# A change to a kernel

A Trainium2 kernel in Tile. Each change is traced through the code before it is run; then its result is given, and at the end why.

## The inputs

From the reference program:

~~~python
D_MODEL = 1024
BATCH = 1
SEQ = 512
DEPTH = 2
GRID_W = 64
CTX_LEN = 256
N_EVEN = (DEPTH + 1) // 2
N_ODD = DEPTH // 2
HEAD_DIM = 64
ATTN_HEADS = (D_MODEL // 2) // HEAD_DIM
ATTN_KV_HEADS = ATTN_HEADS // 4
ATTN_GROUP = ATTN_HEADS // ATTN_KV_HEADS
WINDOW = 128
ATTN_BLOCK = 128
ROPE_BASE = 10000.0
HGRN_EXPAND = 128
HGRN_WIDTH = D_MODEL // 2
HGRN_HEADS = HGRN_WIDTH // HGRN_EXPAND
HGRN_DK = HGRN_EXPAND
HGRN_DV = HGRN_EXPAND
CHUNK = 64
RET_HEADS = 4
RET_DK = D_MODEL // RET_HEADS
RET_DV = 2 * RET_DK
RET_BASE = 10000.0
FFN_HIDDEN = -(-8 * D_MODEL // (3 * 256)) * 256
A_Q = ATTN_HEADS * HEAD_DIM
A_KV = ATTN_KV_HEADS * HEAD_DIM
EVEN_PARTS = (('a_q', A_Q), ('a_k', A_KV), ('a_v', A_KV), ('b_q', HGRN_WIDTH), ('b_ff', HGRN_WIDTH),
              ('b_fb', HGRN_WIDTH), ('b_i', HGRN_WIDTH), ('b_g', HGRN_WIDTH))
EVEN_IN = A_Q + 2 * A_KV + 5 * HGRN_WIDTH
EVEN_OUT = A_Q + HGRN_HEADS * HGRN_DV
ODD_OUT = RET_HEADS * RET_DV
EPS = 1e-6
DEPTH_2 = 1
def setup_inputs(seed=0):
    out = dict(first_inputs(seed))
    for name, value in second_inputs(seed + 1).items():
        if name != "x":
            out[name + "_2"] = value
    return out
def setup_inputs(seed=0):
    import zlib
    import numpy as np
    out = dict(_drawn_inputs(seed))
    spreads = {}
    factors = {'norm_g': 4.55,
     'attn_qk_norm_g': 8.0,
     'attn_sink': 8.0,
     'hgrn_out_norm_g': 8.0,
     'hgrn_lb': 8.0,
     'norm_w_2': 7.304,
     'ada_b_2': 8.0,
     'a_log_2': 2.966,
     'dn_norm_w_2': 8.0,
     'final_norm_w_2': 2.786}
    for name, (base, spread) in spreads.items():
        noise = np.random.default_rng([zlib.crc32(name.encode()), seed]).standard_normal(out[name].shape)
        drawn = base * np.exp(spread * noise) if base else spread * noise
        out[name] = jnp.asarray(drawn.astype(out[name].dtype))
    for name, factor in factors.items():
        out[name] = (out[name] * factor).astype(out[name].dtype)
    return out
~~~

## The kernel

This version passes the check below. Parts that the changes do not touch are left out, as marked.

~~~python
import math
from contextlib import ExitStack
import numpy as np
import concourse.bass as bass
import concourse.tile as tile
from concourse import mybir
F32 = mybir.dt.float32
F32R = mybir.dt.float32r
BF16 = mybir.dt.bfloat16
U8 = mybir.dt.uint8
AF = mybir.ActivationFunctionType
ALU = mybir.AluOpType
AX = mybir.AxisListType
PSUM = bass.MemoryType.PSUM
P = 128
D = 1024
KT = 8
LAT = 512
CTX = 256
TOK = LAT + CTX
EPS = 1e-6
NEG = -1.0e30
FFN = 2816
class Group:
    def __init__(self, i):
        self.i, self.c0, self.m = i, i * LAT, CTX if i else LAT
# ... lines 27 to 35 left out
    def __init__(self, g, i, c0=0, m=None):
        self.g, self.i, self.c0, self.m = g, i, c0, m or g.m
# ... lines 38 to 44 left out
class Core:
    def __init__(self, ctx, tc, a):
        self.ctx, self.tc, self.nc, self.a = ctx, tc, tc.nc, a
        self.n = 0
        self.bg = []
# ... lines 50 to 52 left out
        self.cp = ctx.enter_context(tc.tile_pool(name="cp", bufs=1, reuse_waits="tile"))
# ... lines 54 to 58 left out
    def weights(self, stack, NR, NW, first=0, split=0):
# ... lines 60 to 66 left out
    def wt(self, kind, shape, dt=F32):
        bufs = self.wbufs[kind]
        self.wi[kind] = (self.wi.get(kind, -1) + 1) % len(bufs)
        pool, tag = bufs[self.wi[kind]]
        return self.T(pool, shape, tag, dt)
    def silu(self, out, x):
        self.silus.append(self.nc.scalar.activation(out, x, AF.Silu).ins.name)
    def norm_pool(self, stack):
        self.np = stack.enter_context(self.tc.tile_pool(name=self.nm("np"), bufs=1, reuse_waits="tile"))
    def norm_banks(self, stack):
        self.nps = stack.enter_context(self.tc.tile_pool(name=self.nm("nps"), bufs=1, space=PSUM, side="right", reuse_waits="tile"))
# ... lines 78 to 84 left out
    def T(self, pool, shape, tag, dt=F32, bufs=None):
        return pool.tile(shape, dt, tag=tag, name=self.nm(tag), bufs=bufs)
    def feat(self, pool, g, tag):
        one = lambda t: Tiles(self.T(pool, [P, 6, g.m], tag + t, F32R), self.T(pool, [P, 2, g.m], tag + t + "2", F32R))
# ... lines 89 to 100 left out
    def wsplit(self, rv):
        H = self.wt("wh", [P, 1024], F32R)
        L = self.wt("wl", [P, 1024], F32R)
        self.nc.scalar.activation(H, rv, AF.Copy)
        self.nc.gpsimd.tensor_tensor(L, rv, f32(H), ALU.subtract)
        return H, L
    def wcols(self, w, c0, engs=None):
        r = self.wt("wr", [P, 2048])
        rv = r.rearrange("p (k c) -> p k c", k=KT)
# ... lines 110 to 129 left out
    def gemm2(self, pss, ws, part, between=None):
        for k in range(KT):
            if between and k == 4:
                between(last)
            for ps, (wH, wL) in zip(pss, ws):
                last = self.mm3(ps[:, part.c], wH[:, k, :], wL[:, k, :], *part.split(k), k == 0, k == KT - 1)
    def split(self, src, H, L, eng=None):
        self.nc.scalar.activation(H, src, AF.Copy)
        (eng or self.nc.gpsimd).tensor_tensor(L, src, f32(H), ALU.subtract)
    def sigm(self, out, x):
        a = self.nc.scalar.activation
        a(out, x, AF.Exp, scale=-1.0)
        a(out, out, AF.Ln, bias=1.0)
        a(out, out, AF.Exp, scale=-1.0)
    def vgemm(self, pt, g, i, w, cs):
        ts = slice((i % 4) * P, (i % 4 + 1) * P)
        for k in range(KT):
            H, L = w[k // 4]
            c = slice((k % 4) * 256, (k % 4) * 256 + 256)
            self.mm3(pt[:, cs], g.H[:, k, ts], g.L[:, k, ts], H[:, c], L[:, c], k == 0, k == KT - 1)
    def wrows(self, w, c0):
        r = self.wt("wr", [P, 2048])
        self.nc.sync.dma_start(r.rearrange("p (k c) -> p k c", k=KT), w[:, c0:c0 + 256].rearrange("(k p) c -> p k c", p=P))
        return [self.wsplit(r[:, j * 1024:(j + 1) * 1024]) for j in range(2)]
    def setup(self):
# ... lines 155 to 162 left out
        self.mb = self.T(cp, [P, 120], "mb")
        self.cv = self.T(cp, [P, 96], "cv")
        self.modT = [self.T(cp, [P, 48, 2], f"modT{i}") for i in range(2)]
        self.adaT = self.T(cp, [P, 24, 2], "adaT")
        self.cond = self.T(cp, [P, KT, 32], "cond")
        nc.vector.memset(self.cond, 0.0)
    def flip(self, ps, src, n, dst):
        pt = self.T(ps, [P, 512], "sm")
        self.nc.tensor.transpose(pt[:, :n], src[:n], self.ident[:n, :n])
        self.nc.vector.tensor_copy(dst, pt[:, :n])
    def conditions(self, ps, pp):
# ... lines 174 to 179 left out
        self.silu(self.cond[:, :, 0:3], self.pT[:, 0:24].rearrange("p (i k) -> p k i", i=3))
    def params(self, ps, pp):
# ... lines 182 to 186 left out
        row = 0
        for ap in (a["norm_g"].rearrange("l n (r p) -> (l n r) p", p=P),
                   a["norm_w_2"].rearrange("l (r p) -> (l r) p", p=P),
                   a["hgrn_lb"].rearrange("l (r p) -> (l r) p", p=P),
                   a["hgrn_out_norm_g"], a["dn_norm_w_2"]):
            n = ap.shape[0]
            nc.sync.dma_start(r1[row:row + n, :], ap)
            row += n
        r3 = self.T(pp, [96, P], "r3")
        nc.sync.dma_start(r3, a["conv_w_2"].rearrange("l t (r p) -> (l t r) p", p=P))
        for src, n, dst in ((r1, 50, self.pT[:, 24:74]), (r2, 120, self.mb), (r3, 96, self.cv)):
            self.flip(ps, src, n, dst)
    def matvec(self, ps, sb, i0, w, c0, ncol, bias, dst, tag="mv"):
        nc, cond = self.nc, self.cond
        nj = ncol // 512
# ... lines 202 to 227 stand in the diff
        per = 2048 // m
        sel = self.T(sb, [P, 2, 32], "msel")
        nc.gpsimd.memset(sel, 0.0)
        acc = self.T(sb, [P, 2048], "macc")[:, :n * m].rearrange("p (i m) -> p i m", i=n)
        for i in range(n):
            nc.gpsimd.memset(sel[:, i, i:i + 1], 1.0)
        for k0 in range(0, KT, per):
            r = self.wt("wr", [P, per, m])
            self.load(r, w[k0 * P:(k0 + per) * P, c0:c0 + m].rearrange("(k p) c -> p k c", p=P))
            for k in range(per):
                for i in range(n):
                    c = self.cond[:, k0 + k, i0 + i:i0 + i + 1]
                    if k0 + k == 0:
                        self.behind(nc.vector.tensor_scalar(acc[:, i, :], r[:, k, :], c, None, ALU.mult).ins, self.norm_end)
                    else:
                        nc.vector.scalar_tensor_tensor(acc[:, i, :], r[:, k, :], c, acc[:, i, :], ALU.mult, ALU.add)
            yield
        yield
        rows = self.T(sb, [P, 512], "mrow")
        pt = self.T(ps, [P, 512], tag)
        for i in range(n):
            for j in range(nj):
                nc.tensor.matmul(pt[32 * j:32 * j + 32, :], sel[:, i, :], acc[:, i, j * 512:(j + 1) * 512], start=i == 0,
                                 stop=i == n - 1, skip_group_check=True)
        nc.vector.tensor_copy(rows[:32 * nj], pt[:32 * nj])
        self.mv_out(ps, rows, nj, 0, n, bias, dst, tag)
    def mv_out(self, ps, rows, nj, i0, n, bias, dst, tag):
        np_ = 32 * nj
        pt = self.T(ps, [P, 512], tag)
        for b in range(4):
            self.nc.tensor.transpose(pt[:, b * np_:(b + 1) * np_], rows[:np_, b * P:(b + 1) * P], self.ident[:np_, :np_])
        pv = pt[:, :4 * np_].rearrange("p (b j i) -> p j b i", b=4, j=nj)[:, :, :, i0:i0 + n]
        bv = bias.rearrange("p (j b) -> p j b", b=4).unsqueeze(3).to_broadcast([P, nj, 4, n])
        self.nc.vector.tensor_tensor(dst.rearrange("p (j b) i -> p j b i", b=4), pv, bv, ALU.add)
    def tick(self, n=1):
        while n > 0 and self.bg:
            try:
                next(self.bg[0])
                n -= 1
            except StopIteration:
                self.bg.pop(0)
    def later(self, n, f, *args):
        at = self.tc.cur_priority
        self.tc.cur_priority = at + n
        f(*args)
        self.tc.cur_priority = at
    def affine(self, g, mod, shift, scale, i):
        A = self.T(self.np, [P, KT], "nA", bufs=4)
        self.nc.vector.scalar_tensor_tensor(A, mod[:, scale * 8:scale * 8 + 8, i], 1.0, g, ALU.add, ALU.mult)
        return A, mod[:, shift * 8:shift * 8 + 8, i]
    def rstd(self, out, ps, inv):
        nc = self.nc
        n = out.shape[0]
        nc.scalar.activation(out, ps, AF.Ln, scale=inv, bias=self.eps[:n])
# ... lines 282 to 285 left out
    def norm_stats(self, part, ps=None, after=None, psum=False):
        nc, sb, m = self.nc, self.np, part.m
        acc = self.T(sb, [P, CTX if part.i else LAT], f"nacc{part.i}")[:, :m]
        for k in range(KT):
            if k == 0:
                nc.scalar.activation(acc, part.x(k), AF.Square)
            else:
                sq = (self.T(self.nps, [P, 512], "nt", bufs=2) if psum else self.T(sb, [P, LAT], "nsq", bufs=2))[:, :m]
                nc.scalar.activation(sq, part.x(k), AF.Square)
                nc.vector.tensor_tensor(acc, acc, sq, ALU.add)
        pool, tag = ps or (self.nps, "nr")
        r = self.T(pool, [P, 512], tag)[:, :m]
        ins = nc.tensor.matmul(r, self.ones, acc, start=True, stop=True).ins
# ... lines 299 to 304 left out
        A, S = mod
# ... lines 306 to 320 left out
    def norm(self, part, mod, ps=None, after=None, psum=False):
# ... lines 322 to 327 left out
    def ffn(self, ps, sb, groups, gates, w_in, w_out, ticks, pre, parts, between, hook):
        nc = self.nc
        two = len(groups) == 2
        def wdown(c):
            r = self.wt("wr", [P, 2048])
            rv = r.rearrange("p (k c) -> p k c", k=2)
# ... lines 334 to 344 left out
        whole = [Part(g, 0) for g in groups]
        every = [(m_, p) for m_ in range(KT) for p in whole]
        last = FFN // 256 - 1
        before = None
        for c in range(last + 1):
            side = lambda i: self.tick(1 if 0 < c < ticks[1] and i < ticks[0] else 0)
# ... lines 351 to 397 left out
            before, old = hid, before
# ... lines 399 to 428 left out
def even_consts():
# ... lines 430 to 434 left out
    rows = np.arange(P) % 32
# ... lines 436 to 452 left out
class Even(Core):
    def even_setup(self, cp, sh):
# ... lines 455 to 460 left out
        self.scan = self.T(sh, [P, 2, TOK], "scan", BF16)
# ... lines 462 to 464 left out
        self.hmask = self.T(sh, [P, 2, LAT], "hmask", U8)
        hm = self.T(sh, [P, 2, P], "hcm")
# ... lines 467 to 472 left out
        self.qkg = self.T(cp, [P, 2], "qkg")
        for h in range(2):
            nc.sync.dma_start(self.qkg[h * 64:(h + 1) * 64, :], a["attn_qk_norm_g"][0].rearrange("i d -> d i"))
        nc.vector.tensor_scalar(self.qkg[:, 0:1], self.qkg[:, 0:1], 0.125, None, ALU.mult)
        lbr = self.pT[:, 64:72]
        self.lb = self.T(cp, [P, 3, 4], "lb")
        mx = self.T(cp, [P, 4], "lbm")
        e = self.T(cp, [P, 2, 4], "lbe")
        nc.vector.tensor_tensor(mx, lbr[:, 0:4], lbr[:, 4:8], ALU.max)
        for i in range(2):
            nc.vector.tensor_tensor(e[:, i, :], lbr[:, 4 * i:4 * i + 4], mx, ALU.subtract)
        nc.scalar.activation(e, e, AF.Exp)
        nc.vector.tensor_tensor(mx, e[:, 0, :], e[:, 1, :], ALU.add)
        nc.vector.reciprocal(mx, mx)
        lb = self.lb
        nc.vector.tensor_tensor(lb[:, 0, :], e[:, 0, :], mx, ALU.mult)
        nc.vector.tensor_scalar(lb[:, 1, :], lb[:, 0, :], -1.0, 1.0, ALU.mult, ALU.add)
        nc.vector.tensor_scalar(lb[:, 2, :], lb[:, 0, :], 1.0, None, ALU.subtract)
    def mask_setup(self, cp):
        nc, a = self.nc, self.a
        with self.tc.tile_pool(name="mskt", bufs=1, reuse_waits="tile") as pp:
# ... lines 494 to 499 left out
    def qk_norm(self, ps, sb, pl, pc, gain, out):
        nc = self.nc
        raw = self.T(sb, [P, TOK], "qraw")
        sq = self.T(sb, [P, TOK], "qsq")
        for c0, m, pt in ((0, LAT, pl), (LAT, CTX, pc)):
            cs = slice(c0, c0 + m)
            nc.scalar.activation(raw[:, cs], pt[:, :m], AF.Copy)
            nc.scalar.activation(sq[:, cs], pt[:, :m], AF.Square)
            st = self.T(ps, [P, 512], "sm")
            nc.tensor.matmul(st[:, :m], self.bones, sq[:, cs], start=True, stop=True)
            self.rstd(sq[:, cs], st[:, :m], 1.0 / 64)
            dst = out[:, cs] if c0 else raw[:, cs]
            nc.vector.scalar_tensor_tensor(dst, raw[:, cs], gain, sq[:, cs], ALU.mult, ALU.mult)
        rt = self.T(ps, [P, 512], "sm")
        nc.tensor.matmul(rt, self.rot, raw[:, :LAT], start=True, stop=True)
        nc.vector.tensor_tensor(sq[:, :LAT], rt, self.rope[:, 1, :], ALU.mult)
        nc.gpsimd.tensor_tensor(raw[:, :LAT], raw[:, :LAT], self.rope[:, 0, :], ALU.mult)
        nc.vector.tensor_tensor(out[:, :LAT], raw[:, :LAT], sq[:, :LAT], ALU.add)
    def attend(self, ps, sb, q, k, vt, t, i, yq):
        nc = self.nc
        lat = i < 4
        js = [j for j in (i - 1, i, i + 1) if 0 <= j < 4] if lat else []
        n = len(js) * P
# ... lines 523 to 535 stand in the diff
                    nc.tensor.matmul(s[:, n - P:n], self.identb, self.maskb[:, P:2 * P], start=False, stop=True)
# ... lines 537 to 543 stand in the diff
            tt(mx, mx, m2, ALU.max)
        tt(mx, mx, sink, ALU.max)
        nc.vector.tensor_scalar(nm, mx, -1.0, None, ALU.mult)
        Pt = self.T(sb, [P, 10, P], "aP", bufs=2)
# ... lines 548 to 554 stand in the diff
                                     AF.Exp, bias=nm[:, kc], accum_out=s2[:, kc])
        tt(m2, sink, nm, ALU.add)
        nc.scalar.activation(m2, m2, AF.Exp)
        tt(s1, s1, m2, ALU.add)
        if lat:
            tt(s1, s1, s2, ALU.add)
        nc.vector.reciprocal(s1, s1)
        PT = self.T(sb, [P, 10, P], "aPT")
        for b0 in range(0, 2 * nb, 4):
            m = min(4, 2 * nb - b0)
            tp = self.T(ps, [P, 512], "sm")
            for b in range(m):
                nc.tensor.transpose(tp[:, b * P:(b + 1) * P], Pt[:, b0 + b, :], self.ident)
            tv = tp[:, :m * P].rearrange("p (b c) -> p b c", c=P)
# ... lines 569 to 573 left out
        for kv, rs in enumerate(kvs):
            for b, j in enumerate([4, 5] + js):
                nc.tensor.matmul(po[:, rs], PT[:, kv * nb + b, :], vt[:, j, rs], start=(b == 0), stop=(b == nb - 1))
# ... lines 577 to 579 left out
        nc.scalar.activation(yq[:, qs], po[:, P:2 * P], AF.Copy)
    def hgrn_dir(self, sb, d, h, pl, pc):
        nc = self.nc
        s = self.T(sb, [P, TOK], "hs", bufs=3)
        nc.scalar.activation(s[:, :LAT], pl, AF.Exp, scale=-1.0)
        nc.scalar.activation(s[:, LAT:], pc[:, :CTX], AF.Exp, scale=-1.0)
        nc.scalar.activation(s, s, AF.Ln, bias=1.0)
        nc.scalar.activation(s, s, AF.Exp, scale=-1.0)
        cum = self.T(sb, [P, TOK], f"hc{d}")
        nc.scalar.activation(cum, s, AF.Ln, scale=self.lb[:, 1, h:h + 1], bias=self.lb[:, 0, h:h + 1])
        nc.gpsimd.tensor_scalar(s, s, self.lb[:, 2, h:h + 1], self.lb[:, 1, h:h + 1], ALU.mult, ALU.add)
        c = cum if d == 0 else cum[:, TOK - 1::-1]
        nc.vector.tensor_tensor_scan(c, self.scan[:, d, :] if d == 0 else self.scan[:, 1, TOK - 1::-1], c, 0.0, ALU.mult, ALU.add)
        return s, cum
    def hgrn_part(self, ps, sb, d, q, k, cum, c0, m):
# ... lines 595 to 597 left out
        cs = slice(c0, c0 + m)
        c3 = cum[:, cs].rearrange("p (n c) -> p n c", c=P)
        h3 = cum[:, cs].rearrange("p (n c) -> p n c", c=64)
        r, last, mid = (32, 127, 63) if d == 0 else (31, 0, 64)
# ... lines 602 to 606 left out
        nc.scalar.activation(aN[:, :nt].unsqueeze(2), c3[:, :, last:last + 1], AF.Exp)
# ... lines 608 to 617 left out
        hk, hq = (slice(0, 64), slice(64, P)) if d == 0 else (slice(64, P), slice(0, 64))
# ... lines 619 to 636 left out
        st = self.T(ps, [P, 512], "sm")
        s3 = st.rearrange("p (j t) -> p j t", t=P)
        o3 = self.hsT[d].rearrange("p (j t) -> p j t", t=P)
        m3 = self.hmask[:, d, :].rearrange("p (j t) -> p j t", t=P)
        for j in range(nt):
            for b in range(4):
                rows = slice(32 * b, 32 * b + 32)
                n = b // 2
                tr = slice(n * 64 + (32 if d == 0 and b % 2 == 1 else 0), n * 64 + (32 if d == 1 and b % 2 == 0 else 64))
                kc = slice(j * P + 32 * b, j * P + 32 * b + 32)
                nc.tensor.matmul(s3[rows, j, tr], ke[:, kc], qe[:, j * P + tr.start:j * P + tr.stop], start=True, stop=True,
                                 skip_group_check=True)
                if n == d:
                    nc.tensor.matmul(s3[rows, j, hq], x[:, kc], x3[:, j, hq], start=True, stop=True, skip_group_check=True)
        for b in range(4):
            rows = slice(32 * b, 32 * b + 32)
            tr = slice(32 * b, P) if d == 0 else slice(0, 32 * b + 32)
            nc.vector.copy_predicated(o3[rows, :nt, tr], m3[rows, :nt, tr], s3[rows, :nt, tr])
        return aN, qi, kt
    def hgrn_head(self, ps, pso, sb, h, q, g, kc, S, v, yq):
        nc = self.nc
        for c0, m in ((LAT, CTX), (0, LAT)):
            nt = m // P
            prep = [self.hgrn_part(ps, sb, d, q, *kc[d], c0, m) for d in range(2)]
            o = self.T(pso, [P, 512], "ho")
            t0 = c0 // P
            for d in range(2):
                for j in range(nt):
                    js = slice(j * P, (j + 1) * P)
                    nc.tensor.matmul(o[:, js], v[:, t0 + j, h * P:(h + 1) * P], self.hsT[d][:, js],
                                     start=(d == 0 and j == 0), stop=False, skip_group_check=True)
            dS = [self.T(ps, [P, 512], "sm") for _ in range(2)]
            for step in range(nt):
                for d in range(2):
                    aN, qi, kt = prep[d]
                    n = step if d == 0 else nt - 1 - step
                    ns = slice(n * P, (n + 1) * P)
                    ds = dS[d][:, ns]
                    if S[d] is not None:
                        nc.tensor.matmul(o[:, ns], S[d], qi[:, ns], start=False, stop=(step == nt - 1 and d == 1),
                                         skip_group_check=True)
                    if c0 == 0 and step == nt - 1:
# ... lines 679 to 681 left out
                    if S[d] is None:
                        nc.vector.tensor_copy(s2, ds)
                    else:
                        nc.vector.scalar_tensor_tensor(s2, S[d], aN[:, n:n + 1], ds, ALU.mult, ALU.add)
                    S[d] = s2
            cs = slice(c0, c0 + m)
# ... lines 688 to 693 left out
            nc.vector.scalar_tensor_tensor(r[:, :m], o[:, :m], self.pT[:, 72:73], r[:, :m], ALU.mult, ALU.mult)
            nc.gpsimd.tensor_tensor(yq[:, cs], r[:, :m], g[:, cs], ALU.mult)
    def even_mixer(self, groups, ydram, side, mid, out):
        nc, tc, a = self.nc, self.tc, self.a
        w = a["even_w_in"][0]
        PARTS = ((0, LAT), (LAT, CTX))
        with tc.tile_pool(name="ev", bufs=1, reuse_waits="tile") as sb, tc.tile_pool(name="evmm", bufs=2, space=PSUM, reuse_waits="tile") as pm, \
                tc.tile_pool(name="evsm", bufs=5, space=PSUM, reuse_waits="tile") as ps, tc.tile_pool(name="evo", bufs=1, space=PSUM, reuse_waits="tile") as pso, ExitStack() as hst:
            sh = hst.enter_context(tc.tile_pool(name="evh", bufs=1, side="right", reuse_waits="tile"))
            self.even_setup(sb, sh)
            self.hsT = []
            for d in range(2):
                t = self.T(sh, [P, LAT], f"hsT{d}")
# ... lines 707 to 715 stand in the diff
                return out
            def pair(c0, c1):
                r = self.wt("wr", [P, 2048])
                rv = r.rearrange("p (j k c) -> p j k c", j=2, k=KT)
                for j, c in enumerate((c0, c1)):
                    nc.sync.dma_start(rv[:, j], w[:, c:c + P].rearrange("(k p) c -> p k c", p=P))
                out = []
                for j in range(2):
                    H, L = self.wsplit(r[:, j * 1024:(j + 1) * 1024])
                    out.append((H.rearrange("p (k c) -> p k c", k=KT), L.rearrange("p (k c) -> p k c", k=KT)))
# ... lines 726 to 738 stand in the diff
            nc.scalar.activation(vr[:, LAT:], pc[:, :CTX], AF.Copy)
            vt = self.T(sb, [P, 6, P], "avt")
            for b0, m in ((0, 4), (4, 2)):
                tp = self.T(ps, [P, 512], "sm")
                for b in range(m):
                    nc.tensor.transpose(tp[:, b * P:(b + 1) * P], vr[:, (b0 + b) * P:(b0 + b + 1) * P], self.ident)
                nc.vector.tensor_copy(vt[:, b0:b0 + m, :], tp[:, :m * P].rearrange("p (b c) -> p b c", c=P))
            v = self.T(sh, [P, 6, 512], "hv")
            for half in range(2):
                ws = self.wrows(w, 2304 + half * 256)
                for i in range(6):
                    pt = self.T(pm, [P, 512], "mm")
                    self.vgemm(pt, groups[i // 4], i, ws, slice(0, 256))
                    nc.vector.tensor_copy(v[:, i, half * 256:(half + 1) * 256], pt[:, :256])
            side(ps, sb)
            for hd in range(4):
                wf, wb = pair(1280 + hd * P, 1792 + hd * P)
                wq, wg = pair(768 + hd * P, 2816 + hd * P)
                kc = []
                for d, wt in ((0, wf), (1, wb)):
# ... lines 759 to 770 stand in the diff
                if hd < 3:
# ... lines 772 to 788 stand in the diff
                ys.append(yq)
                if hd < 3:
                    nc.sync.dma_start(ydram[:, hd, :], yq)
            self.tick(99)
            out(pm, sb, ys)
    def even_out_a(self, pm, groups, pools, gates, ydram, ys):
        nc, w = self.nc, self.a["even_w_out"][0]
        parts = []
        for g, pool, tag in zip(groups, pools, "hc"):
            parts.append([self.T(pool, [P, 6, g.m], tag + t, F32R) for t in "HL"]
                         + [[self.T(pool, [P, 2, g.m], tag + t + "2") for t in "HL"]])
        for k in range(6):
            for g, (yH, yL, stage) in zip(groups, parts):
                yr = stage[k // 2 % 2][:, k % 2, :]
                nc.sync.dma_start(yr, ydram[:, k, g.c0:g.c0 + g.m])
                self.split(yr, yH[:, k, :], yL[:, k, :], nc.vector)
        for u in range(4):
            c = slice(u * 256, (u + 1) * 256)
            r = self.wt("wr", [P, 2048])
            rv = r.rearrange("p (k c) -> p k c", k=KT)
            for kv in range(2):
                nc.sync.dma_start(rv[kv * 64:(kv + 1) * 64, 0:3, :],
                                  w[kv * 256:kv * 256 + 192, c].rearrange("(k p) c -> p k c", p=64))
            nc.sync.dma_start(rv[:, 3:6, :], w[512:896, c].rearrange("(k p) c -> p k c", p=P))
            for j in range(2):
                m_ = u * 2 + j
                H = self.wt("wh", [P, KT, P], F32R)[:, :6]
                L = self.wt("wl", [P, KT, P], F32R)[:, :6]
                self.split(rv[:, 0:6, j * P:(j + 1) * P], H, L)
                for g, gate, (yH, yL, _) in zip(groups, gates, parts):
# ... lines 819 to 821 left out
        self.last = []
        for g, pool, tag in zip(groups, pools, "hc"):
            last = [self.T(pool, [P, 2, g.m], tag + t + "2", F32R) for t in "HL"]
            for k, y in zip((1, 0), ys):
                self.split(y[:, g.c0:g.c0 + g.m], last[0][:, k, :], last[1][:, k, :], nc.vector)
            self.last.append(last)
    def even_out_b(self, ps, groups, gates, hook):
        nc, w = self.nc, self.a["even_w_out"][0]
        r = self.wt("wr", [P, 2048])
        rv = r.rearrange("p (k c) -> p k c", k=2)
        for kv in range(2):
            nc.sync.dma_start(rv[kv * 64:(kv + 1) * 64, 0, :], w[kv * 256 + 192:kv * 256 + 256, :])
        nc.sync.dma_start(rv[:, 1, :], w[896:1024, :])
        ws = [self.wsplit(rv[:, j, :]) for j in range(2)]
        for g, gate, (yH, yL) in zip(groups, gates, self.last):
            for m_ in range(KT):
                ms = slice(m_ * P, (m_ + 1) * P)
# ... lines 839 to 867 left out
class Odd(Even):
    def odd_mixer(self, groups, gate, pre, between, done, tail, hook):
        nc, tc, a = self.nc, self.tc, self.a
        w, wo = a["odd_w_in"][0], a["odd_w_out"][0]
        lat, cx = groups
        with tc.tile_pool(name="od", bufs=1, reuse_waits="tile") as sb, tc.tile_pool(name="odmm", bufs=2, space=PSUM, reuse_waits="tile") as pm, \
                tc.tile_pool(name="odsm", bufs=2, space=PSUM, reuse_waits="tile") as ps, ExitStack() as st, ExitStack() as sto:
# ... lines 875 to 896 left out
            def project(hd, ys, halves=False):
                for u in range(2):
                    r = self.wt("wr", [P, 2048])
                    rv = r.rearrange("p (k c) -> p k c", k=4)
# ... lines 901 to 924 left out
            for hd in range(4):
# ... lines 926 to 930 left out
                else:
                    done()
                    sb2 = st.enter_context(tc.tile_pool(name="od2", bufs=1, reuse_waits="tile"))
# ... lines 934 to 952 left out
                for s in range(6):
                    st = self.T(ps, [P, 512], "sm")
# ... lines 955 to 966 left out
                acc = self.T(sb2, [P, LAT], "racc")
# ... lines 968 to 1007 left out
class Second(Odd):
    def gemm_store(self, pm, sb, wt, g, dst, func, scale=1.0, dil=1):
# ... lines 1010 to 1035 left out
        H = self.T(sb, [P, KT, 16], "bwH", F32R)
        L = self.T(sb, [P, KT, 16], "bwL", F32R)
# ... lines 1038 to 1056 left out
        sm = lambda tag: self.T(sb, [P, 4, 8], tag)
# ... lines 1058 to 1105 left out
    def delta_prep(self, ps, sb, hd, cd):
# ... lines 1107 to 1109 left out
        for i in (1, 0):
# ... lines 1111 to 1114 left out
            st = self.T(ps, [P, 512], "sm")
# ... lines 1116 to 1121 left out
        row = lambda m: m.unsqueeze(1).to_broadcast([P, 4, P])
# ... lines 1123 to 1141 left out
        for b in range(2):
            st = self.T(ps, [P, 512], "sm")
# ... lines 1144 to 1191 left out
    def delta_merge(self, ps, sb, i, h, td):
        nc = self.nc
        c3 = lambda t: t.rearrange("p (c t) -> p c t", c=4)
        row = lambda m: m.unsqueeze(1).to_broadcast([P, 4, P])
# ... lines 1196 to 1214 left out
        for step, mask in ((0, self.l1), (1, self.l2)):
            lm = t2()
            nc.vector.tensor_tensor(lm, Lm, row(mask), ALU.mult)
            X = t2()
# ... lines 1219 to 1228 left out
        S = [None] * len(heads)
# ... lines 1230 to 1254 left out
    def delta(self, pm, ps, sb, cd, bad, yd, fill):
# ... lines 1256 to 1260 left out
        for grp in range(2):
# ... lines 1262 to 1269 left out
            for i in range(4):
# ... lines 1271 to 1273 left out
                st = self.T(ps, [P, 512], "sm")
# ... lines 1275 to 1280 left out
    def dilated_tile(self, ps, sb, gi, q, k, vT, o, lse):
# ... lines 1282 to 1288 left out
        def copy(dst, src):
            if gi:
                n = 4 * gi * gi
                dst, src = dst.rearrange("p (i c) -> p c i", c=n), src.rearrange("p b (c i) -> p (b c) i", c=n // 4)
            else:
                dst = c3(dst)
            nc.scalar.activation(dst, src, AF.Copy)
        vt = self.T(sb, [P, 4, P], "vt", bufs=2)
# ... lines 1297 to 1301 left out
        for e in range(2):
            rs = slice(e * 64, e * 64 + 64)
            cur = self.T(ps, [P, 512], "sm")
            prev = self.T(ps, [P, 512], "sm") if gi == 0 else None
            nc.tensor.matmul(cur, self.identb, cur_mask.unsqueeze(1).to_broadcast([P, 4, P]), start=True, stop=False,
                             skip_group_check=True)
# ... lines 1308 to 1310 left out
            if gi == 0:
                nc.tensor.matmul(prev[:, P:], self.identb, self.maskb[:, 0:P].unsqueeze(1).to_broadcast([P, 3, P]),
                                 start=True, stop=False, skip_group_check=True)
                for b in range(1, 4):
                    bs = slice(b * P, (b + 1) * P)
                    nc.tensor.matmul(prev[:, bs], q[rs, bs], k[rs, (b - 1) * P:b * P], start=False, stop=(b == 3),
                                     skip_group_check=True)
            mx = self.T(sb, [P, 3, 4], "dmx", bufs=2)
# ... lines 1319 to 1391 left out
    def second(self, g, xp_close, out, A):
# ... lines 1393 to 1398 left out
        with tc.tile_pool(name="s0", bufs=1, reuse_waits="tile") as sb, tc.tile_pool(name="s0ps", bufs=2, space=PSUM, reuse_waits="tile") as ps:
# ... lines 1400 to 1406 left out
        with tc.tile_pool(name="s1o", bufs=1, reuse_waits="tile") as so, mm, \
                tc.tile_pool(name="s1sm", bufs=5, space=PSUM, reuse_waits="tile") as ps, ExitStack() as es:
# ... lines 1409 to 1423 left out
            with tc.tile_pool(name="s0c", bufs=1, reuse_waits="tile") as sb:
# ... lines 1425 to 1430 left out
            with tc.tile_pool(name="s2d", bufs=1, reuse_waits="tile") as sd:
# ... lines 1432 to 1449 left out
    def proj_a(self, pm, sb, yad, zad, gad, gbd, yb, G, B):
# ... lines 1451 to 1471 left out
        for u in range(4):
            wb = self.wproj_b(u, 0)
            for j in range(2):
# ... lines 1475 to 1480 left out
                nc.gpsimd.tensor_tensor(g, g, t, ALU.add)
    def proj_b(self, pm, sb, yb, G, B, mH, mL):
        nc = self.nc
        al = slice(None)
        for u in range(4):
            wb = self.wproj_b(u, 1)
            for j in range(2):
# ... lines 1488 to 1492 left out
                nc.vector.tensor_tensor(t, t, G[al, m_, al], ALU.add)
                self.split(t, mH[:, m_, :], mL[:, m_, :], nc.vector)
    def final(self, pm, mH, mL, xd, out):
        nc, tc, a = self.nc, self.tc, self.a
        w = a["w_out_2"][0]
        with tc.tile_pool(name="f", bufs=1, reuse_waits="tile") as sb:
# ... lines 1499 to 1510 left out
            for nh in range(4):
                ns = slice(nh * 256, (nh + 1) * 256)
                ws = self.wrows(w, nh * 256)
                for i in range(4):
# ... lines 1515 to 1517 left out
                    self.vgemm(po, g, i, ws, slice(0, 256))
                    t = self.T(sb, [P, 256], "ft", bufs=2)
                    nc.vector.tensor_tensor(t, po[:, :256], gt[:, ns], ALU.mult)
                    nc.vector.tensor_tensor(x[:, i, ns], x[:, i, ns], t, ALU.add)
                    nc.scalar.activation(t, x[:, i, ns], AF.Square, accum_out=ss[:, i, nh:nh + 1])
                    if nh == 3:
                        r1 = self.T(sb, [P, 1], "fr", bufs=2)
                        nc.vector.tensor_reduce(r1, ss[:, i, :], AX.X, ALU.add)
                        self.rstd(r1, r1, 1.0 / D)
                        for q in range(2):
                            qs = slice(q * 512, (q + 1) * 512)
                            nc.vector.scalar_tensor_tensor(x[:, i, qs], x[:, i, qs], r1, fw[:, qs], ALU.mult, ALU.mult)
                            nc.sync.dma_start(out[0, i * P:(i + 1) * P, qs], x[:, i, qs])
class Kernel(Second):
    def run(self, out):
        nc, tc, a = self.nc, self.tc, self.a
        self.setup()
        self.dp = self.ctx.enter_context(tc.tile_pool(name="dr", bufs=1, space=bass.MemoryType.DRAM))
        lat, cx = groups = [Group(0), Group(1)]
        norm_g = lambda l, n: self.pT[:, 24 + 16 * l + 8 * n:32 + 16 * l + 8 * n]
        mod0, mod1 = self.modT
        def gates(mod, chunk):
# ... lines 1540 to 1550 stand in the diff
            return (stack.enter_context(tc.tile_pool(name=name + "p", bufs=1, space=PSUM, reuse_waits="tile")),
                    stack.enter_context(tc.tile_pool(name=name, bufs=1, reuse_waits="tile")))
        xld = self.T(self.dp, [P, KT, LAT], "xld")
        xcd = self.T(self.dp, [P, KT, CTX], "xcd")
        yd = self.T(self.dp, [P, 6, TOK], "yd")
        hc = ExitStack()
        hcp = hc.enter_context(tc.tile_pool(name="hc", bufs=1, reuse_waits="tile"))
        lat.H, lat.L = self.feat(self.hp, lat, "h")
        cx.H, cx.L = self.feat(hcp, cx, "c")
        with tc.tile_pool(name="x0", bufs=1, reuse_waits="tile") as xp, tc.tile_pool(name="n0", bufs=1, reuse_waits="tile") as sb, \
                tc.tile_pool(name="n0ps", bufs=3, space=PSUM, reuse_waits="tile") as ps, ExitStack() as st:
            self.norm_pool(st)
            self.weights(st, 4, 0, 2)
            lat.x = self.T(xp, [P, KT, LAT], "xl")
            cx.x = self.T(xp, [P, KT, CTX], "xc")
            self.conditions(ps, sb)
# ... lines 1567 to 1573 stand in the diff
            nc.sync.dma_start(xld, lat.x)
            nc.sync.dma_start(xcd, cx.x)
            tc.cur_priority = at
            with self.exp_table():
                parts = [Part(g, g.i) for g in groups]
                rs = [self.norm_stats(p, (ps, "sm")) for p in parts]
                for p, r, mod in zip(parts, rs, mods(0, 0)):
                    self.norm_apply(p, r, mod, False)
            self.mask_setup(self.cp)
        xs, xcs, nb = ExitStack(), ExitStack(), ExitStack()
        def load_x():
            for g, st, xd in ((lat, xs, xld), (cx, xcs, xcd)):
                pool = st.enter_context(tc.tile_pool(name=f"x{g.i}", bufs=1, side="right", reuse_waits="tile"))
                g.x = self.T(pool, [P, KT, g.m], "x")
            for u in range(0, KT, 2):
                for g, xd in ((lat, xld), (cx, xcd)):
# ... lines 1590 to 1596 stand in the diff
        mod = mods(0, 1)
        def first(part, mod, table):
            lat.H, lat.L = self.feat(self.hp, lat, "h")
            if table:
                with self.exp_table():
                    self.norm(part, mod, psum=True)
            else:
                self.norm(part, mod, psum=True)
        self.wi["wh"] = self.wi["wl"] = 0
        with tc.tile_pool(name="eops", bufs=5, space=PSUM, reuse_waits="tile") as ps:
            self.even_out_b(ps, groups, gates(mod0, 2), lambda: first(parts[0], mod[0], False))
        cx.H, cx.L = self.feat(hcp, cx, "c")
        with ExitStack() as st:
            self.weights(st, 3, 2, 0, 4)
            self.chain = ""
            pre = self.ffn_w(a["ffn_w_in"][0], 0)
            ms = st.enter_context(tc.tile_pool(name="mv1", bufs=1, reuse_waits="tile"))
            with tc.tile_pool(name="f0", bufs=1, reuse_waits="tile") as sb, \
                    tc.tile_pool(name="f0ps", bufs=5, space=PSUM, reuse_waits="tile") as ps:
                for i, m, n in ((0, 8, 2), (8, 8, 2), (16, 16, 1), (32, 16, 1)):
                    self.bg.append(self.matvec_dve(ps, ms, 0, n, m * P, a["mod_w"][1], i * P, self.mb[:, 48 + i:48 + i + m],
                                                   mod1[:, i:i + m, 0:n], "mm"))
                now = norm_of(parts[1], mod[1])
                mod = []
                def hook():
                    mod.extend(mods(1, 0))
                    first(parts[0], mod[0], True)
                self.ffn(ps, sb, groups, gates(mod0, 5), a["ffn_w_in"][0], a["ffn_w_out"][0], (3, 11), pre, parts, now, hook)
                self.wi["wr"] = 0
                pre = self.wcols(a["odd_w_in"][0], 0)
        cx.H, cx.L = self.feat(hcp, cx, "c")
        self.chain = None
        nb.close()
        halves = self.halves(lat)
        mod3 = self.affine(norm_g(1, 1), mod1, 3, 4, 0)
        with ExitStack() as st:
            self.weights(st, 1, 0, 0, 2)
            self.odd_mixer(groups, mod1[:, 16:24, 0], pre, norm_of(parts[1], mod[1]), xcs.close, lambda: self.norm_banks(nb),
                           lambda: first(halves[0], mod3, False))
        hcp_close = hc.close
        with ExitStack() as st:
            self.weights(st, 3, 2, 1, 3)
            self.chain = ""
            pre = self.ffn_w(a["ffn_w_in"][1], 0)
            ms = st.enter_context(tc.tile_pool(name="mv2", bufs=1, reuse_waits="tile"))
            with tc.tile_pool(name="f1", bufs=1, reuse_waits="tile") as sb, \
                    tc.tile_pool(name="f1ps", bufs=5, space=PSUM, reuse_waits="tile") as ps:
                for i, m in ((0, 16), (16, 8)):
                    self.bg.append(self.matvec_dve(ps, ms, 2, 1, m * P, a["ada_w_2"][0], i * P, self.mb[:, 96 + i:96 + i + m],
                                                   self.adaT[:, i:i + m, 0:1], "mm"))
                A = []
                def hook():
                    assert not self.bg
                    A.append(self.affine(self.pT[:, 56:64], self.adaT, 0, 1, 0))
                    first(halves[0], A[0], True)
                self.ffn(ps, sb, [lat], gates(mod1, 5)[:1], a["ffn_w_in"][1], a["ffn_w_out"][1], (2, 9), pre, halves,
                         norm_of(halves[1], mod3), hook)
            self.chain = None
        def close():
            nb.close()
            xs.close()
            hcp_close()
        self.second(lat, close, out, A[0])
# ... lines 1660 to 1664 left out
_INS = ["x", "c", "ctx", "c_ctx", "mod_w", "mod_b", "norm_g", "ffn_w_in", "ffn_w_out", "even_w_in", "even_w_out",
# ... lines 1666 to 1683 left out
~~~

## The check

Each version is built for the chip and then run in the instruction-level simulator with its race detector on. The run must end, and the outputs must be finite and agree with the reference within bounds. A version can fail by a data race, a semaphore race, a deadlock, NaN or inf, wrong values, a read of memory that it has not written, or a refusal by the build. The simulator fills memory that was never written with NaN and refuses most reads of bytes that still belong to an earlier tile. Tile gives a tile its slot at its first write; tiles of one tag take their slots in the order in which the code first writes them, while other ready work may be reordered; a deadlock over slots is found when the kernel is built.

## Change 1, to the kernel above

~~~diff
--- before.py
+++ after.py
@@ -202,26 +202,42 @@
         np_ = 32 * nj
         rows = self.T(sb, [P, 512], "mrow")
         per = 2048 // ncol
-        whole = tag == "mv"
-        acc = None
+        acc = self.T(ps, [P, 512], tag)
         for k0 in range(0, KT, per):
-            first, last = not whole or k0 == 0, not whole or k0 + per == KT
-            if first:
-                acc = self.T(ps, [P, 512], tag)
             r = self.wt("wr", [P, 2048])
             rv = r.rearrange("p (k c) -> p k c", k=per)
             nc.sync.dma_start(rv, w[k0 * P:(k0 + per) * P, c0:c0 + ncol].rearrange("(k p) c -> p k c", p=P))
             for kk in range(per):
                 for j in range(nj):
                     nc.tensor.matmul(acc[32 * j:32 * j + 32, :], cond[:, k0 + kk, :], rv[:, kk, j * 512:(j + 1) * 512],
-                                     start=(first and kk == 0), stop=(last and kk == per - 1), skip_group_check=True)
-            if whole or k0 == 0:
-                if last:
-                    nc.vector.tensor_copy(rows[:np_, :], acc[:np_, :])
-            else:
-                nc.vector.tensor_tensor(rows[:np_, :], rows[:np_, :], acc[:np_, :], ALU.add)
+                                     start=(k0 + kk == 0), stop=(k0 + kk == KT - 1), skip_group_check=True)
             yield
+        nc.vector.tensor_copy(rows[:np_, :], acc[:np_, :])
         self.mv_out(ps, rows, nj, i0, 2, bias, dst, tag)
+    def matvec_slow(self, ps, sb, w, c0, bias, dst, tag):
+        nc = self.nc
+        rows = self.T(sb, [P, 512], "mrow")
+        before = None
+        for n in range(2 * KT + 1):
+            if before is not None:
+                r, k, h = before
+                acc = self.T(ps, [P, 512], tag)
+                for j in range(2):
+                    p0 = 64 * h + 32 * j
+                    nc.tensor.matmul(acc[p0:p0 + 32, :], self.cond[:, k, :], r[:, j * 512:(j + 1) * 512], start=True, stop=True,
+                                     skip_group_check=True)
+                hs = slice(64 * h, 64 * h + 64)
+                if k == 0:
+                    nc.vector.tensor_copy(rows[hs, :], acc[hs, :])
+                else:
+                    nc.vector.tensor_tensor(rows[hs, :], rows[hs, :], acc[hs, :], ALU.add)
+            if n < 2 * KT:
+                k, h = n // 2, n % 2
+                r = self.T(sb, [P, 1024], "mwr")
+                nc.sync.dma_start(r, w[k * P:(k + 1) * P, c0 + h * 1024:c0 + (h + 1) * 1024])
+                before = (r, k, h)
+            yield
+        self.mv_out(ps, rows, 4, 0, 2, bias, dst, tag)
     def matvec_dve(self, ps, sb, i0, n, m, w, c0, bias, dst, tag):
         nc = self.nc
         nj = m // 512
@@ -523,13 +539,23 @@
         nb = 2 + len(js)
         qs = slice(i * P, (i + 1) * P)
         kvs = [slice(0, 64), slice(64, 128)]
-        sB = self.T(ps, [P, 512], "sm")
-        sA = [self.T(ps, [P, 512], "sm") for _ in kvs] if lat else None
-        for kv in range(2):
-            nc.tensor.matmul(sB[:, kv * CTX:(kv + 1) * CTX], q[:, qs], k[kv][:, LAT:TOK], start=True, stop=True)
+        sB = [self.T(ps, [P, 512], "sm")]
         if lat:
-            for s, kz in zip(sA, k):
-                nc.tensor.matmul(s[:, :n], q[:, qs], kz[:, js[0] * P:(js[-1] + 1) * P], start=True, stop=False)
+            sB = [sB[0][:, kv * CTX:(kv + 1) * CTX] for kv in range(2)]
+            sA = [self.T(ps, [P, 512], "sm") for _ in kvs]
+        else:
+            sB = [sB[0][:, :CTX], self.T(ps, [P, 512], "sm")[:, :CTX]]
+        def far(kv):
+            nc.tensor.matmul(sB[kv], q[kvs[kv], qs], k[kvs[kv], LAT:TOK], start=True, stop=True)
+        def near(kv):
+            nc.tensor.matmul(sA[kv][:, :n], q[kvs[kv], qs], k[kvs[kv], js[0] * P:(js[-1] + 1) * P], start=True, stop=False)
+        far(0)
+        if lat:
+            near(1)
+            near(0)
+        far(1)
+        if lat:
+            for s in sA:
                 if i > 0:
                     nc.tensor.matmul(s[:, 0:P], self.identb, self.maskb[:, 0:P], start=False, stop=(i == 3))
                 if i < 3:
@@ -537,7 +563,8 @@
         sink = self.sink.rearrange("p (v t) -> p t v", v=2)[:, t, :]
         mx, m2, nm = (self.T(sb, [P, 2], tag, bufs=2) for tag in ("amx", "am2", "anm"))
         tt = nc.vector.tensor_tensor
-        nc.vector.tensor_reduce(mx, sB.rearrange("p (v c) -> p v c", v=2), AX.X, ALU.max)
+        for kv in range(2):
+            nc.vector.tensor_reduce(mx[:, kv:kv + 1], sB[kv], AX.X, ALU.max)
         if lat:
             for kv in range(2):
                 nc.vector.tensor_reduce(m2[:, kv:kv + 1], sA[kv][:, :n], AX.X, ALU.max)
@@ -548,7 +575,7 @@
         s1, s2 = self.T(sb, [P, 2], "as1", bufs=2), self.T(sb, [P, 2], "as2", bufs=2)
         for kv in range(2):
             kc = slice(kv, kv + 1)
-            nc.scalar.activation(Pt[:, kv * nb:kv * nb + 2, :], sB[:, kv * CTX:(kv + 1) * CTX].rearrange("p (b c) -> p b c", b=2),
+            nc.scalar.activation(Pt[:, kv * nb:kv * nb + 2, :], sB[kv].rearrange("p (b c) -> p b c", b=2),
                                  AF.Exp, bias=nm[:, kc], accum_out=s1[:, kc])
             if lat:
                 nc.scalar.activation(Pt[:, kv * nb + 2:(kv + 1) * nb, :], sA[kv][:, :n].rearrange("p (b c) -> p b c", c=P),
@@ -707,9 +734,9 @@
                 nc.vector.memset(t, 0.0)
                 self.hsT.append(t)
             def two(wt):
-                self.later(100, self.tick, 1)
                 out = []
                 for g in groups:
+                    self.tick(1)
                     pt = self.T(pm, [P, 512], "mm")
                     self.gemm(pt[:, :g.m], wt, g.H, g.L)
                     out.append(pt)
@@ -726,13 +753,8 @@
                 return out
             wk, wv = pair(512, 640)
             pl, pc = two(wk)
-            kr = self.T(sb, [P, TOK], "aq")
-            self.qk_norm(ps, sb, pl, pc, self.qkg[:, 1:2], kr)
-            k = [self.T(sb, [P, TOK], f"ak{i}") for i in range(2)]
-            for i in range(2):
-                rs, rz = slice(i * 64, i * 64 + 64), slice(64 - i * 64, 128 - i * 64)
-                nc.gpsimd.memset(k[i][rz, :], 0.0)
-                nc.gpsimd.tensor_copy(k[i][rs, :], kr[rs, :])
+            k = self.T(sb, [P, TOK], "ak")
+            self.qk_norm(ps, sb, pl, pc, self.qkg[:, 1:2], k)
             pl, pc = two(wv)
             vr = self.T(sb, [P, TOK], "qraw")
             nc.scalar.activation(vr[:, :LAT], pl, AF.Copy)
@@ -759,12 +781,21 @@
                     pl, pc = two(wt)
                     kc.append(self.hgrn_dir(sh, d, hd, pl, pc))
                 q = self.T(sh, [P, TOK], "hq", bufs=2)
-                g = self.T(sh, [P, TOK], "hg", bufs=2)
+                g = self.T(sh, [P, TOK], "hg")
                 for wt, dst in ((wq, q), (wg, g)):
                     for (c0, m), pt in zip(PARTS, two(wt)):
                         cs = slice(c0, c0 + m)
                         self.sigm(dst[:, cs], pt[:, :m])
                         nc.vector.tensor_tensor(dst[:, cs], dst[:, cs], pt[:, :m], ALU.mult)
+                r = self.wt("wr", [P, 2048])[:, :1024]
+                rv = r.rearrange("p (k c) -> p k c", k=KT)
+                for kv in range(2):
+                    c = kv * 256 + hd * 64
+                    nc.sync.dma_start(rv[:, :, kv * 64:(kv + 1) * 64], w[:, c:c + 64].rearrange("(k p) c -> p k c", p=P))
+                H, L = self.wsplit(r)
+                pl, pc = two((H.rearrange("p (k c) -> p k c", k=KT), L.rearrange("p (k c) -> p k c", k=KT)))
+                aq = self.T(sb, [P, TOK], "aq")
+                self.qk_norm(ps, sb, pl, pc, self.qkg[:, 0:1], aq)
                 yq = self.T(sb, [P, TOK], "yq", bufs=2)
                 self.hgrn_head(ps, pso, sh, hd, q, g, kc, [None, None], v, yq)
                 ys = [yq]
@@ -772,17 +803,7 @@
                     nc.sync.dma_start(ydram[:, 3 + hd, :], yq)
                 else:
                     hst.close()
-                r = self.wt("wr", [P, 2048])[:, :1024]
-                rv = r.rearrange("p (k c) -> p k c", k=KT)
-                for kv in range(2):
-                    c = kv * 256 + hd * 64
-                    nc.sync.dma_start(rv[:, :, kv * 64:(kv + 1) * 64], w[:, c:c + 64].rearrange("(k p) c -> p k c", p=P))
-                H, L = self.wsplit(r)
-                if hd == 3:
                     mid()
-                pl, pc = two((H.rearrange("p (k c) -> p k c", k=KT), L.rearrange("p (k c) -> p k c", k=KT)))
-                aq = self.T(sb, [P, TOK], "aq")
-                self.qk_norm(ps, sb, pl, pc, self.qkg[:, 0:1], aq)
                 yq = self.T(sb, [P, TOK], "yq", bufs=2)
                 for i in range(6):
                     self.attend(ps, sb, aq, k, vt, hd, i, yq)
@@ -1540,11 +1561,12 @@
             return [mod[:, chunk * 8:chunk * 8 + 8, i] for i in range(2)]
         def mods(l, n):
             return [self.affine(norm_g(l, n), self.modT[l], 3 * n, 3 * n + 1, i) for i in range(2)]
-        def matvecs(ps, sb, l, parts, tag="mv"):
-            for i in parts:
-                c = slice(i * 16, i * 16 + 16)
-                self.bg.append(self.matvec(ps, sb, 0, a["mod_w"][l], i * 2048, 2048,
-                                           self.mb[:, l * 48 + i * 16:l * 48 + i * 16 + 16], self.modT[l][:, c, :], tag))
+        def matvec_at(i):
+            return a["mod_w"][0], i * 2048, self.mb[:, i * 16:i * 16 + 16], mod0[:, i * 16:i * 16 + 16, :]
+        def slow(ps, sb):
+            for i in (1, 2):
+                w, c0, bias, dst = matvec_at(i)
+                self.bg.append(self.matvec_slow(ps, sb, w, c0, bias, dst, "sm"))
         def norm_of(part, mod):
             return lambda ps, after: self.norm(part, mod, ps, after)
         def side(stack, name):
@@ -1567,7 +1589,8 @@
             self.load_tokens(ps, sb, groups, range(4))
             self.params(ps, sb)
             self.load_tokens(ps, sb, groups, range(4, 6))
-            matvecs(*side(st, "mva"), 0, [0])
+            w, c0, bias, dst = matvec_at(0)
+            self.bg.append(self.matvec(*side(st, "mva"), 0, w, c0, 2048, bias, dst))
             self.tick(99)
             at = tc.cur_priority
             tc.cur_priority = at + 300
@@ -1590,7 +1613,7 @@
                     nc.sync.dma_start(g.x[:, u:u + 2, :], xd[:, u:u + 2, :])
         def out_a(pm, sb, ys):
             self.even_out_a(pm, groups, (self.hp, hcp), gates(mod0, 2), yd, ys)
-        self.even_mixer(groups, yd, lambda ps, sb: matvecs(ps, sb, 0, [1, 2], "sm"), load_x, out_a)
+        self.even_mixer(groups, yd, slow, load_x, out_a)
         self.norm_pool(xs)
         self.norm_banks(nb)
         parts = [Part(g, g.i) for g in groups]
~~~

### Trace

1. Hunks in diff order.
- `matvec`: one `acc` per call, `start` at `k0 + kk == 0`, copy after the loop.
- New `matvec_slow`: tags "mrow", "mwr" (bufs 1, pool `ev`), one "sm" PSUM tile per trip.
- `attend`: `k` is one tile, score matmuls read partitions `kvs[kv]`; `sB` becomes a list; order far(0), near(1), near(0), far(1).
- `attend`: reduce and Exp read `sB[kv]`.
- `two`: one tick per group, not one deferred tick per call.
- `kr` and zero-padded `ak0`/`ak1` replaced by "ak".
- "hg" to one buffer; the `aq` projection and `qk_norm` move ahead of `hgrn_head`; `mid()` follows `hst.close()`.
- `run`: `matvec_at`, `slow`, direct `matvec` call.

2. `matvec`. The call passes `ncol` 2048 and the default tag "mv": `per` = 1, `nj` = 4. Trip k0 = 0 issues four `start=True` matmuls into partitions 0-31, 32-63, 64-95, 96-127; trips 1 to 7 accumulate; k0 = 7 sets `stop`. Does one start clear another group's bits? The Trainium skill, "PSUM — Partial Sum Buffer", gives the cleared region as bank times written quadrants, and each `j` owns a quadrant. The copy `rows[:128]` follows trip 7. Arguments `(*side(st, "mva"), 0, w, c0, 2048, bias, dst)` fit `(ps, sb, i0, w, c0, ncol, bias, dst)`.

3. `matvec_slow` by hand. n = 0: load k = 0, h = 0. n = 1: matmuls into partitions 0-31 and 32-63, copy to `rows[0:64]`, load (0, 1). n = 2: partitions 64-95, 96-127, copy to `rows[64:128]`. n = 3: k = 1, add into `rows[0:64]`. n = 16: consumes (7, 1), no load. Both halves are written by the k = 0 copy before any add, and `acc[hs]` is exactly the 64 partitions just written. Quadrant 2h + j holds columns c0 + (2h + j)·512, the layout `mv_out` expects with `nj` = 4. The add has one PSUM input and one SBUF input on equal partitions. Column 31 of `cond` is covered by the memset in `setup`. The lhsT [128, 32] and rhs [128, 512] are both F32.

4. Slots for "mwr" and "mrow". One buffer: the load of trip n is traced after the matmuls reading the earlier tile, so the release precedes the claim. The second generator writes "mrow" first at its n = 1, after the first generator's `mv_out`. `acc` is written and read within one trip, so it holds an "sm" slot across no yield.

5. Tick count. Each generator yields 17 times, 34 in all. Per head `two` runs 5 times with 2 ticks: 10 per head, 40 in all after `side(ps, sb)`. Generator 1 takes ticks 1-17; tick 18 runs its `mv_out` and starts generator 2, whose yields are ticks 18-34; tick 35, in head 3, runs its `mv_out`. `mod0[:, 16:48]` is thus written before `out(pm, sb, ys)` reads `gates(mod0, 2)`. Ticks in `two(wk)` and `two(wv)` meet an empty `bg`. A tick now falls between the two gemms of `two`; it touches "sm", not "mm" or "wr", which leaves the rotation of `wt` intact.

6. Moved `aq` block. It claims "wr", "wh", "wl" after `two(wg)` is traced, so the readers of the previous weights precede it. "aq" has one buffer: head hd+1 writes it after head hd's `attend` calls are traced; `kr` no longer shares the tag. "mm" has 2 slots, freed by the `sigm`/multiply lines above. "hg" of head hd+1 waits on `nc.gpsimd.tensor_tensor(yq[:, cs], r[:, :m], g[:, cs], ...)` of head hd, traced earlier. `qk_norm` writes `out[:, LAT:]` in the loop and `out[:, :LAT]` last, so all of "ak" is written. Space: "ak0", "ak1" (6 KiB) give way to "ak" and "mwr" (3 + 4 KiB) in `ev`; "hg" drops 3 KiB in `evh`. Growth is small.

7. Score values. Before, `q[:, qs]` contracted over 128 partitions against a `k` with the other half zeroed; now 64 partitions `kvs[kv]` of both. The sum is equal. kv = 0 starts at partition 0, kv = 1 at partition 64, which by the Trainium skill, "TensorE: Matmul & The Clock Gate", makes them different row tiles, able to run concurrently, with matmuls starting and ending in program order. The removed memsets and copies on GpSimd carried only the `kr` to `k[i]` dependency; `k` now depends directly on `qk_norm`.

8. Banks for context tiles, i = 4, 5. `sB` = two separate tiles; far(0) on row tile 0 and far(1) on row tile 64 write different live tiles, hence different banks. "sm" use is 2, plus `tp`, within 5.

9. Banks for latent tiles. Let X be the `sB` tile, Y = `sA[0]`, Z = `sA[1]`. For i = 0 (`n` = 256): far(0) rows 0-63 into X columns 0-255; near(1) rows 64-127 into Z; near(0) rows 0-63 into Y; far(1) rows 64-127 into X columns 256-511. i = 1 has `n` = 384, i = 3 has `n` = 256, same pattern. Adjacent matmuls always differ in bank. far(1)'s `start=True` clears bits of X but not data, and nothing accumulates onto far(0)'s columns, so values stand.

10. Are far(0) and far(1) ordered? Both write bank X, all 128 output partitions, from different row tiles. The Trainium skill, "PSUM — Partial Sum Buffer", states that different row tiles must not write one bank at the same time, that software has to synchronise them, and that such writes raise a collision or give wrong sums. The column ranges are disjoint, so no data dependency joins the two; Tile gives two TensorE instructions queue order only, which does not cover row tiles. Does the interleaving close it? The intended chain is that near(0) follows far(0) on row tile 0 and far(1) follows near(1) on row tile 64. Program order makes far(1) start after near(0) starts and end after it ends; no printed line makes far(1) wait for far(0) to complete, and no semaphore or manual edge appears between them. The separation rests on occupancy of the row tiles, not on a wait. This pair stays open from `attend` with hd = 0, i = 0.

11. Masks. `self.identb` matmuls use all 128 rows and accumulate into Z and Y with `start=False`, onto columns whose bits near(kv) set; they overlap those columns, and their row span includes the writer's tile. Reductions read `sB[kv]` [128, 256] and `sA[kv][:, :n]`, all written.

12. Weighing. Steps 2-8 and 11 close on printed lines: no slot cycle, no unwritten read, equal arithmetic. One fault remains: two row tiles writing bank X in step 10 with only queue order between them, met at the first latent `attend`. It would show as a PSUM bank conflict before any wrong value. A pass is possible if the two intervening matmuls count as ordering, but no wait backs that. The forecast is a race on the `sB` bank.

Verdict before the run: it fails with a data race (chance of passing: 36 in 100).

### Result

The version failed with a data race.

~~~text
PsumBankConflict: PSUM bank conflict (core 0): PE WRITE(sm_276_1647) and the earlier PE WRITE(sm_276_1647) both use PSUM bank 6, partitions 0-31, and nothing orders them: the earlier instruction is PE instruction #991 and engine PE is only synchronized with PE instructions through #981. PSUM collision: two Tensor Engine matmuls from different row tiles (stationary operands at SBUF partitions 0 and 64, tiling mode 64x128) write the same PSUM bank quadrant (partitions 0-127 and 0-127) without ordering. The PE array runs different row tiles of one tiling mode concurrently; on trn2 this is NRT error 1004 (PSUM_COLLISION) at 4 or more fp32 columns per matmul and silently wrong sums at 1-2 columns.
Prior Instruction I-1650 :  PE Matmult out=[dt.float32@sm_276_1647_set:[[512, 128], [1, 256]]] in=[dt.float32@ak_122_547_set+512:[[768, 64], [1, 256]], dt.float32@aq_206_1338_set:[[768, 64], [1, 128]]] start_tensor_calc=True stop_tensor_calc=True tile_size=(64, 128) tile_position=(0, 0) 
Current Instruction I-1653 :  PE Matmult out=[dt.float32@sm_276_1647_set+256:[[512, 128], [1, 256]]] in=[dt.float32@ak_122_547_set+49664:[[768, 64], [1, 256]], dt.float32@aq_206_1338_set+49152:[[768, 64], [1, 128]]] start_tensor_calc=True stop_tensor_calc=True tile_size=(64, 128) tile_position=(64, 0)  update:S[PE_49]+=4
~~~

## Trying a fix

Step 10 found it: I-1650 is `far(0)` (PE #991, row tile 0), I-1653 is `far(1)` (row tile 64), both in `sm_276_1647`, bank 6; PE is synchronized only through #981. A repair must give each row tile its own bank, as context tiles already have.

~~~diff
--- before.py
+++ after.py
@@ -540,10 +540,6 @@
         qs = slice(i * P, (i + 1) * P)
         kvs = [slice(0, 64), slice(64, 128)]
-        sB = [self.T(ps, [P, 512], "sm")]
-        if lat:
-            sB = [sB[0][:, kv * CTX:(kv + 1) * CTX] for kv in range(2)]
-            sA = [self.T(ps, [P, 512], "sm") for _ in kvs]
-        else:
-            sB = [sB[0][:, :CTX], self.T(ps, [P, 512], "sm")[:, :CTX]]
+        sB = [self.T(ps, [P, 512], "sm")[:, :CTX] for _ in kvs]
+        sA = [self.T(ps, [P, 512], "sm") for _ in kvs] if lat else None
         def far(kv):
             nc.tensor.matmul(sB[kv], q[kvs[kv], qs], k[kvs[kv], LAT:TOK], start=True, stop=True)
~~~

Each of the four score matmuls now opens its own live bank, so no two row tiles share one. A latent `attend` holds four of the five "sm" slots; `tp` takes the fifth, and further tiles wait only for reductions and Exps traced earlier, so no slot cycle appears. The 128-row masks after 64-row scores, which follow the reported pair, remain the main risk; `dilated_tile` already mixes both heights in one bank. Chance of passing: 85 in 100.

The patched version passed the check.

The pass confirms that the shared `sB` bank was the fault, and the masks raised no second one. The patched version was not run on a chip. It cures the fault: each row tile has its own bank. It gives up one spare "sm" slot per latent tile. The sentence before the patch that a repair must give each row tile its own bank is too strict: a wait that orders `far(1)` after `far(0)` would also repair it. The forecast's "wait only for reductions and Exps" leans on left-out lines: a later `tp` may also wait for an earlier one's copy.

## Why change 1 failed

Two matmuls from different row tiles of one tiling mode may not write the same quadrant of one PSUM bank at the same time, and software has to order them or part them; the rule is in the message and, more broadly worded, in step 10. Before the change `q[:, qs]` met zero-padded `k[kv]` over 128 partitions, so both context matmuls used the full height of the array and one bank was enough.

At 256 columns an overlap on a chip gives error 1004; whether the intervening matmuls prevent it there was not run.

The trace in hindsight. Step 10 decided it, building on the row-tile reading in step 7 and the bank map in step 9. Step 7 understates the removed memsets and copies: besides a dependency they supplied the zero padding that let both context matmuls span all 128 partitions. The doubt in step 12, whether two intervening matmuls count as ordering, is settled: the detector does not count them. Steps 5 and 6 lean on left-out lines (the bodies of `gemm` and `weights`, and the unprinted parts of `hgrn_part`, `hgrn_head` and `attend`, which could hold further ticks). The patched version changes only the allocation of `sB` and `sA`, so its pass supports steps 2 to 6, 8 and 11 together, with none of those hunks tested alone.

To carry over. When a change replaces a zero-padded 128-partition matmul by matmuls on operand slices starting at different partitions, list which PSUM tile each one writes, and on which partitions. Two row tiles of one tiling mode that write the same 32-partition quadrant of one bank need a wait, an explicit drain or separate tiles; disjoint columns do not count as ordering, nor, for the detector, do other matmuls issued between them.
